# A change to a kernel

A Trainium2 kernel in raw Bass. Each change is traced through the code before it is run; then its result is given, and at the end why.

## The inputs

From the reference program:

~~~python
D_MODEL = 1024
BATCH = 1
SEQ = 256
DEPTH = 2
GRID_W = 64
CTX_LEN = 256
EPS = 1e-6
N_MOD = 9
DN_HEADS = 4
DN_HEAD_DIM = 128
DN_WIDTH = DN_HEADS * DN_HEAD_DIM
CONV_WIDTH = 3
DN_CHUNK = 64
DIFF_HEADS = 4
DIFF_QK_DIM = 64
DIFF_V_DIM = 2 * DIFF_QK_DIM
DIFF_WIDTH = DIFF_HEADS * DIFF_V_DIM
Q_BLOCK = 128
ROPE_BASE = 10000.0
RET_HEADS = 8
RET_KEY_DIM = D_MODEL // RET_HEADS
RET_VALUE_DIM = 2 * RET_KEY_DIM
RET_V_WIDTH = RET_HEADS * RET_VALUE_DIM
RET_CHUNK = 64
D_FF = 2816
N_AB_LAYERS = (DEPTH + 1) // 2
N_RET_LAYERS = DEPTH // 2
AB_SIZES = [DN_WIDTH] * 4 + [2 * DN_HEADS] * 2 + [DIFF_WIDTH] * 3
AB_IN = sum(AB_SIZES)
RET_SIZES = [RET_HEADS * RET_KEY_DIM] * 2 + [RET_V_WIDTH] * 2
RET_IN = sum(RET_SIZES)
kernel_name = "hybrid_deltanet_diffattn_retention_macaron_dit"
F32 = jnp.float32
~~~

The reference program's inputs, by name, type and shape:

~~~text
x: float32 [1, 256, 1024]
c: float32 [1, 1024]
ctx: float32 [1, 256, 1024]
c_ctx: float32 [1024]
ada_w: float32 [2, 1024, 9216]
ada_b: float32 [2, 9216]
norm_w: float32 [2, 3, 1024]
final_norm_w: float32 [1024]
ffn_w_in: float32 [2, 2, 1024, 5632]
ffn_w_out: float32 [2, 2, 2816, 1024]
ab_w_in: float32 [1, 1024, 3600]
ab_conv_w: float32 [1, 3, 1536]
dn_A_log: float32 [1, 2, 4]
dn_dt_bias: float32 [1, 2, 4]
dn_norm_w: float32 [1, 128]
diff_lambda: float32 [1, 4, 64]
diff_subln_w: float32 [1, 128]
ab_w_out: float32 [1, 1024, 1024]
ret_w_in: float32 [1, 1024, 6144]
ret_decay_logit: float32 [1, 2, 8]
ret_w_out: float32 [1, 2048, 1024]
~~~

## The kernel

This version passes the check below. Parts that the changes do not touch are left out, as marked.

~~~python
import math
import numpy as np
import concourse.bass as bass
from concourse import mybir
F32 = mybir.dt.float32
F32R = mybir.dt.float32r
BF16 = mybir.dt.bfloat16
ALU = mybir.AluOpType
ACT = mybir.ActivationFunctionType
AX = mybir.AxisListType
P = 128
D = 1024
KD = D // P
SEQ = 256
T = 2 * SEQ
NT = T // P
# ... lines 17 to 23 left out
CTX, LAT = slice(0, SEQ), slice(SEQ, T)
NEG = -1.0e30
LEVELS = 7
C_ID, C_ONE, C_TRIF, C_TRIB, C_CUTF, C_CUTB, C_ROTD, C_ROTR = range(8)
C_COSD, C_SIND = 8 * P, 8 * P + SEQ
NCONST = 8 * P + 2 * SEQ
def constants():
# ... lines 31 to 46 left out
    inv = f32(10000.0) ** (-np.arange(0, axis, 2, dtype=f32) / f32(axis))
# ... lines 48 to 68 left out
class Tally:
    def __init__(self, sem):
        self.sem, self.n, self.i, self.k = sem, 0, 0, 0
    def inc(self, instruction, by=1):
        instruction.then_inc(self.sem, by)
        self.n += by
    def now(self):
        return self.n + self.i * self.k
    def enter(self, i, k):
        self.i, self.k, self.at = i, k, self.n
    def wait_by(self, eng):
        eng.wait_ge(self.sem, self.now())
    def leave(self, rounds):
        assert self.n - self.at == self.k, (self.n, self.at, self.k)
        self.n = self.at + rounds * self.k
# ... lines 84 to 86 left out
def build(nc, a):
    sems = {}
    def sem(name):
        if name not in sems:
            sems[name] = nc.alloc_semaphore(name)
        return sems[name]
# ... lines 93 to 95 left out
    def put(name, shape, dt=F32, at=None):
        size = int(np.prod(shape[1:])) * (2 if dt == BF16 else 4)
        if at is None:
            at = cursor[0]
            cursor[0] += (size + 31) // 32 * 32
            assert cursor[0] <= end, (name, cursor[0], end)
        return nc.alloc_sbuf_tensor_at(name, shape, dt, offset=at), at
    x, _ = put("x", [P, KD, T])
    h_hi, at_h = put("h_hi", [P, KD, T], F32R)
    h_lo, _ = put("h_lo", [P, KD, T], F32R)
    w_raw = [put(f"w_raw{i}", [P, 2048])[0] for i in range(2)]
    w_hi, w_lo = [None, None], [None, None]
    w_hi[0], at_ring = put("w_hi0", [P, 2048], F32R)
    w_lo[0], _ = put("w_lo0", [P, 2048], F32R)
    w_hi[1], _ = put("w_hi1", [P, 2048], F32R)
# ... lines 111 to 117 stand in the diff
    prod, at_prod = put("prod", [P, 2, T])
    const, _ = put("const", [P, NCONST])
    mcol, _ = put("mcol", [P, 2, NADA])
    mbias, _ = put("mbias", [P, NADA])
    norm_g, _ = put("norm_g", [P, 7, KD])
    mod, _ = put("mod", [P, 6, 3, 2, KD])
    mod_tmp, _ = put("mod_tmp", [P, 2, KD])
    conv_w, _ = put("conv_w", [P, 12, 3])
    vecs, _ = put("vecs", [P, 8])
    gate_in, _ = put("gate_in", [P, 2, 32])
    small, _ = put("small", [P, 512])
    hid_hi, _ = put("hid_hi", [P, FA, T], F32R, at=at_r)
    hid_lo, _ = put("hid_lo", [P, FA, T], F32R, at=at_r + FA * T * 4)
    ada0, _ = put("ada0", [P, KD, D], at=at_r)
    c_cols = small[:, 440:440 + 2 * KD]
    KB = 1024
    dn, _ = put("dn", [P, 4, DNH, T], at=at_r)
    df, _ = put("df", [P, 3 * DFH, T], at=at_r + 32 * KB)
    df_v, _ = put("df_v", [P, NT, DFH, P], at=at_r + 56 * KB)
    df_o, _ = put("df_o", [P, NT, DFH, P], at=at_r + 64 * KB)
    k_tok, _ = put("k_tok", [P, NT, DNH, P], at=at_r + 32 * KB)
    v_tok, _ = put("v_tok", [P, NT, DNH, P], at=at_r + 40 * KB)
    dn_sq, _ = put("dn_sq", [P, 2, DNH, T], at=at_r + 48 * KB)
    gram_t, delta_t, sys_t, cut_t, inv_n, inv_t, xbuf, v_new, state, k_stage = ([None, None] for _ in range(10))
    spots = [at_r + 48 * KB + 2 * KB * i for i in range(8)] + [at_h + 2 * KB * i for i in range(12)]
    for d in range(2):
        for buf, name in ((delta_t, "decay_t"), (gram_t, "qk_t"), (sys_t, "sys_t"), (cut_t, "cut_t"),
                          (inv_n, "inv"), (inv_t, "inv_t"), (xbuf, "xbuf"), (v_new, "v_new"),
                          (state, "state"), (k_stage, "k_stage")):
            buf[d], _ = put(f"{name}{d}", [P, DNH, P], at=spots.pop(0))
    levels, _ = put("levels", [P, 2 * LEVELS * P], at=at_r + 64 * KB)
    dn_o, _ = put("dn_o", [P, NT, DNH, P], at=at_r + 16 * KB)
    y_dn, _ = put("y_dn", [P, DNH, T], at=at_r)
    o_sq, _ = put("o_sq", [P, NT * DNH, P], at=at_r + 8 * KB)
    df_sq, _ = put("df_sq", [P, NT * DFH, P], at=at_r)
    y_df, _ = put("y_df", [P, DFH, T], at=at_h + 24 * KB)
    rq, _ = put("rq", [P, RH, SEQ], at=at_r)
    rk, _ = put("rk", [P, RH, T], at=at_r + 8 * KB)
    rv, _ = put("rv", [P, NT, 2 * D], at=at_r + 24 * KB)
    rg, _ = put("rg", [P, 16, SEQ], at=at_r + 56 * KB)
    ry_hi, _ = put("ry_hi", [P, 16, SEQ], F32R, at=at_r + 56 * KB)
    ry_lo, _ = put("ry_lo", [P, 16, SEQ], F32R, at=at_r + 8 * KB)
    rc, _ = put("rc", [P, 12 * SEQ], at=at_ada)
    r_decay = [put(f"r_decay{i}", [P, 4 * SEQ], at=at_h + 4 * KB * i)[0] for i in range(2)]
    r_back = [put(f"r_back{i}", [P, 4 * SEQ], at=at_h + (8 + 4 * i) * KB)[0] for i in range(2)]
    r_probs = [put(f"r_probs{i}", [P, 4 * SEQ], at=at_h + (16 + 4 * i) * KB)[0] for i in range(2)]
    r_kst = [put(f"r_kst{i}", [P, T], at=at_h + (24 + 2 * i) * KB)[0] for i in range(2)]
    r_square, _ = put("r_square", [P, 2 * SEQ], at=at_h + 28 * KB)
    ps = nc.alloc_psum_tensor("ps", [P, 8, 512], F32)
    NRM = 4
    def c_(i):
        return const[:, i * P:(i + 1) * P]
    ident, ones = c_(C_ID), c_(C_ONE)
# ... lines 171 to 187 left out
    def tiles(key, t0):
        return lambda r: a[key][bass.ds(t0 + r, 1)].rearrange("a p n -> (a p) n")
    ffn_runs(0)
    run("diff", 6, 2048, tiles("w_ab", 0))
    run("ab", 1, D, lambda r: a["w_ab16"])
    run("conv", 6, 2048, tiles("w_ab", 6))
    run("z", 2, 2048, tiles("w_ab", 12))
    run("about", KD, D, tiles("w_ab_out", 0))
# ... lines 196 to 207 left out
        _, s0, n, _, _ = R[name]
# ... lines 209 to 230 left out
    acc_free = sem("acc_free")
    silu_done = sem("silu_done")
    hidden_hi = sem("hidden_hi")
    hidden_lo = sem("hidden_lo")
# ... lines 235 to 241 stand in the diff
    shifted = sem("shifted")
    h_hi_done = sem("h_hi_done")
    h_lo_done = sem("h_lo_done")
    ada_ready = [sem(f"ada_ready{i}") for i in range(2)]
    ada_dot = sem("ada_dot")
    loaded = sem("loaded")
    c_silu = sem("c_silu")
    norms = ["n00", "n01", "n02", "n10", "n11", "n12", "fin"]
    chunks_before = {n: KD * i for i, n in enumerate(norms)}
# ... lines 251 to 257 left out
    ADA_SHIFT = KD
    ADA_START = 2 * KD
    c_loaded, x_loaded = sem("c_loaded"), sem("x_loaded")
    ada0_ready, ada0_done = [sem(f"ada0_ready{k}") for k in range(KD)], sem("ada0_done")
    def sp_program(sp):
# ... lines 263 to 269 left out
        for dst, key in ((mbias[:], "mbias"), (norm_g[:], "norm_g"), (conv_w[:], "conv_w"),
                         (vecs[:, 0:1], "dn_norm"), (vecs[:, 1:2], "subln")):
# ... lines 272 to 274 left out
        sp.dma_start(small[:, 0:16], a["ret_decay"][0, :].partition_broadcast(P)).then_inc(loaded, 16)
        sp.dma_start(small[:, 64:320], a["lam"][0, :].partition_broadcast(P)).then_inc(loaded, 16)
# ... lines 277 to 296 left out
        sp.dma_start(a["out"], x[:, :, LAT]).then_inc(sem("out_stored"), 16)
        sp.wait_ge(sem("out_stored"), 16)
    ADA_BEFORE_DN = ADA_START + 60 + 2
    def pool_program(pool):
        def tile(t, slot, wait=True):
            if wait:
                pool.wait_ge(ada_dot, 2 * t - 2)
            index = t if isinstance(t, int) and t < ADA_SHIFT else t - ADA_START + ADA_SHIFT
# ... lines 305 to 308 left out
        for t in range(2):
            pool.wait_ge(ada_dot, 2 * (ADA_SHIFT - 1 + t))
            tile(ADA_START + t, t, wait=False)
        with pool.Fori(0, (ADA_BEFORE_DN - ADA_START - 2) // 2) as i:
            for b in range(2):
                tile(ADA_START + 2 + 2 * i + b, b)
# ... lines 315 to 320 left out
    def split_hi(act, s, slot, elems, deferred=False):
        act.wait_ge(raw_ready[slot], 8 * (s - slot) + 16)
        if not (isinstance(s, int) and s < 2):
            act.wait_ge(step_done, s - 1)
        act.activation(w_hi[slot][:, 0:elems], w_raw[slot][:, 0:elems], ACT.Copy).then_inc(hi_ready, 1)
    def act_up(act, name, cols):
        u0 = ups_before[name]
        n = cols.stop - cols.start
        def body(s, slot, r, ahead):
            act.wait_ge(step_done, s + 1)
            act.activation(sil[:, slot, 0:n], ps[:, 2 * slot, cols], ACT.Silu).then_inc(silu_done, 1)
            if ahead:
                split_hi(act, s + 2, slot, ahead)
            act.wait_ge(acc_free, s + 3)
            act.activation(hid_hi[:, bass.ds(r, 1), cols].rearrange("p a n -> p (a n)"), prod[:, slot, 0:n],
# ... lines 336 to 342 left out
    def act_square(act, norm, r, slot, cols):
        n = cols.stop - cols.start
        if not (isinstance(r, int) and chunks_before[norm] + r < 2):
            act.wait_ge(ssq_done, chunks_before[norm] + r - 1)
        act.activation(prod[:, slot, 0:n], x[:, bass.ds(r, 1), cols].rearrange("p a n -> p (a n)"),
                       ACT.Square).then_inc(sq_ready, 1)
    warm_root, _ = put("warm_root", [P, 1])
    warmed = sem("warmed")
    def act_down_norm(act, name, norm, cols):
        s0 = R[name][1]
        def body(s, slot, r, ahead):
            if ahead:
                split_hi(act, s + 2, slot, ahead)
            if isinstance(r, int) and r == KD - 1:
                act.activation(warm_root[:], vecs[:, 2:3], ACT.Sqrt).then_inc(warmed, 1)
            act.wait_ge(acc_free, s + 3)
            act_square(act, norm, r, slot, cols)
        walk(act, name, body)
# ... lines 361 to 367 stand in the diff
        def one(c, b):
            act.wait_ge(normed, base_c + c + 1)
            if not (isinstance(c, int) and base_c + c < 2):
                act.wait_ge(h_lo_done, base_c + c - 1)
            for st, cols in live(norm):
                last = act.activation(sil[:, b, cols], prod[:, b, cols], ACT.Identity,
                                      bias=mod[:, k, 1, st, bass.ds(c, 1)], scale=mod[:, k, 0, st, bass.ds(c, 1)])
            last.then_inc(shifted, 1)
            act.wait_ge(shifted, base_c + c + 1)
            cols = streams_of(norm)
            act.activation(h_hi[:, bass.ds(c, 1), cols].rearrange("p a n -> p (a n)"), sil[:, b, cols],
# ... lines 379 to 384 left out
    def streams_of(norm):
        return slice(live(norm)[0][1].start, T)
    def live(norm):
        return ((1, LAT),) if norm in ("n12", "fin") else ((0, CTX), (1, LAT))
    ALL = slice(0, T)
    def scalar_program(act):
        act.wait_ge(c_loaded, 48)
        act.activation(c_cols, c_cols, ACT.Silu).then_inc(c_silu, 1)
        act.activation(silu_c[:], silu_c[:], ACT.Silu).then_inc(c_silu, 1)
        act.wait_ge(sem("eps_set"), 1)
# ... lines 395 to 400 stand in the diff
        split_hi(act, 1, 1, ELEMS[1])
        act_modulate(act, "n00")
        act_up(act, "up0a", ALL)
        act_plain(act, "down0a")
        act_up(act, "up0b", ALL)
        act_down_norm(act, "down0b", "n01", ALL)
        act_root(act, "n01", 0, 1.0 / D)
        act_modulate(act, "n01")
        act_ab(act)
        act_down_norm(act, "about", "n02", ALL)
        act_root(act, "n02", 0, 1.0 / D)
        act_modulate(act, "n02")
# ... lines 413 to 415 left out
        act_down_norm(act, "down1b", "n10", ALL)
        act_root(act, "n10", 0, 1.0 / D)
        act_modulate(act, "n10")
# ... lines 419 to 421 left out
        act_down_norm(act, "down2b", "n11", ALL)
        act_root(act, "n11", 0, 1.0 / D)
        act_modulate(act, "n11")
        act_ret(act)
        act_down_norm(act, "retout", "n12", LAT)
        act_root(act, "n12", 2, 1.0 / D)
        act_modulate(act, "n12")
        act_up(act, "up3a", LAT)
        act_plain(act, "down3a")
        act_up(act, "up3b", LAT)
        act_down_norm(act, "down3b", "fin", LAT)
        act_root(act, "fin", 2, 1.0 / D)
    order_v = Tally(sem("vector_order"))
# ... lines 435 to 438 left out
    def ada_tile(dve, t, slot):
        dve.wait_ge(ada_ready[slot], 8 * ((t if isinstance(t, int) and t < ADA_SHIFT else t - ADA_START + ADA_SHIFT) - slot) + 16)
        for st in range(2):
            if not (isinstance(t, int) and t == 0 and st == 0):
                dve.wait_ge(ada_dot, 2 * t + st)
            dve.scalar_tensor_tensor(out=ada_product[:], in0=ada_w[:, slot, :], scalar=1.0, in1=silu_c[:, st, :],
                                     op0=ALU.mult, op1=ALU.mult, accum_out=mcol[:, st, bass.ds(t, 1)]) \
               .then_inc(ada_dot, 1)
    ada_next = [0]
    def dve_up(dve, name, cols, ada):
        u0, t0 = ups_before[name], ada_next[0]
        n = cols.stop - cols.start
        def body(s, slot, r, ahead):
            dve.wait_ge(silu_done, u0 + r + 1)
            if not (isinstance(r, int) and u0 + r < 2):
                dve.wait_ge(hidden_lo, u0 + r - 1)
            dve.tensor_tensor(prod[:, slot, 0:n], sil[:, slot, 0:n], ps[:, 2 * slot + 1, cols], ALU.mult) \
               .then_inc(acc_free, 1)
# ... lines 457 to 459 left out
            dve.tensor_tensor(hid_lo[:, bass.ds(r, 1), cols].rearrange("p a n -> p (a n)"), prod[:, slot, 0:n],
                              hid_hi[:, bass.ds(r, 1), cols].rearrange("p a n -> p (a n)").bitcast(F32),
                              ALU.subtract).then_inc(hidden_lo, 1)
            for q in range(ada):
                ada_tile(dve, t0 + ada * r + q, (t0 + q) % 2)
        walk(dve, name, body, skip=2)
        ada_next[0] += ada * R[name][2]
    def dve_down(dve, name, norm_gate, streams, ada):
        k, t0 = norms.index(norm_gate), ada_next[0]
        def body(s, slot, r, ahead):
            dve.wait_ge(step_done, s + 1)
            for st, cols in streams:
                xc = x[:, bass.ds(r, 1), cols].rearrange("p a n -> p (a n)")
                last = dve.scalar_tensor_tensor(out=xc, in0=ps[:, 2 * slot, cols],
                                                scalar=mod[:, k, 2, st, bass.ds(r, 1)], in1=xc,
                                                op0=ALU.mult, op1=ALU.add)
            last.then_inc(acc_free, 1)
            if ahead:
                split_lo(dve, s + 2, slot, ahead)
            if ada:
                ada_tile(dve, t0 + r, (t0 + slot + R[name][1]) % 2)
        walk(dve, name, body)
        ada_next[0] += R[name][2] if ada else 0
    def dve_mod(dve, norm):
        k = norms.index(norm)
        t = 3 * KD * k
        def bias(m):
            return over(mbias[:, t + m * KD:t + (m + 1) * KD], 2)
        dve.wait_ge(ada_dot, 2 * (t + 3 * KD)) if norm != "n00" else None
        order_v.inc(dve.tensor_tensor(mod_tmp[:], mcol[:, :, t + KD:t + 2 * KD], bias(1), ALU.add))
        order_v.wait_by(dve)
        order_v.inc(dve.scalar_tensor_tensor(out=mod[:, k, 0], in0=mod_tmp[:], scalar=1.0,
                                             in1=over(norm_g[:, k, :], 2), op0=ALU.add, op1=ALU.mult))
        dve.tensor_tensor(mod[:, k, 1], mcol[:, :, t:t + KD], bias(0), ALU.add).then_inc(mod_ready, 1)
        order_v.wait_by(dve)
    def dve_gate(dve, norm):
        k = norms.index(norm)
        t = 3 * KD * k + 2 * KD
        dve.wait_ge(ada_dot, 2 * (t + KD))
        order_v.inc(dve.tensor_tensor(mod_tmp[:], mcol[:, :, t:t + KD], over(mbias[:, t:t + KD], 2), ALU.add))
        order_v.wait_by(dve)
# ... lines 501 to 516 stand in the diff
        dve.wait_ge(mod_ready, norms.index(norm) + 1)
        def flat(ap, c):
            return ap[:, bass.ds(c, 1), cols].rearrange("p a n -> p (a n)")
# ... lines 520 to 526 stand in the diff
               .then_inc(h_lo_done, 1)
        normalise(0, 0)
        normalise(1, 1)
        with dve.Fori(0, (KD - 2) // 2) as i:
# ... lines 531 to 536 left out
    BOTH = ((0, CTX), (1, LAT))
    ONLY = ((1, LAT),)
    def vector_program(dve):
        dve.memset(vecs[:, 2:3], EPS).then_inc(sem("eps_set"), 1)
        for slot in range(2):
            dve.memset(sil[:, slot], 0.0).then_inc(acc_free, 1)
        dve.wait_ge(c_silu, 2)
        for t in range(ADA_SHIFT):
            ada_tile(dve, t, t % 2)
        dve.wait_ge(x_loaded, 32)
        dve_rstd(dve, "n00", 0)
# ... lines 548 to 550 left out
        order_v.inc(dve.tensor_scalar(vecs[:, 1:2], vecs[:, 1:2], 1.0 - LAMBDA_INIT, None, ALU.mult))
        dve.wait_ge(ada0_done, 1)
        dve.tensor_copy(mcol[:, :, ADA_SHIFT:ADA_START],
                        ps[:, 5, 0:2 * KD].rearrange("p (n s) -> p s n", s=2)).then_inc(ada_dot, 2 * KD)
        ada_next[0] = ADA_START
        dve.wait_ge(ada_dot, 2 * ADA_START)
        dve_mod(dve, "n00")
        dve_modulate(dve, "n00")
        dve_up(dve, "up0a", ALL, 2)
        dve_gate(dve, "n00")
        dve_down(dve, "down0a", "n00", BOTH, 1)
        dve_up(dve, "up0b", ALL, 2)
        dve_down(dve, "down0b", "n00", BOTH, 1)
        dve_mod(dve, "n01")
        dve_rstd(dve, "n01", 0)
        dve_modulate(dve, "n01")
        dve_ab(dve)
        dve_gate(dve, "n01")
        dve_down(dve, "about", "n01", BOTH, 0)
        dve_mod(dve, "n02")
        dve_rstd(dve, "n02", 0)
        dve_modulate(dve, "n02")
        dve_gate(dve, "n02")
        dve_up(dve, "up1a", ALL, 2)
        dve_down(dve, "down1a", "n02", BOTH, 1)
        dve_up(dve, "up1b", ALL, 2)
        dve_down(dve, "down1b", "n02", BOTH, 1)
        dve_mod(dve, "n10")
        dve_rstd(dve, "n10", 0)
        dve_modulate(dve, "n10")
        dve_gate(dve, "n10")
        dve_up(dve, "up2a", ALL, 0)
        dve_down(dve, "down2a", "n10", BOTH, 1)
        dve_up(dve, "up2b", ALL, 0)
        dve_down(dve, "down2b", "n10", BOTH, 0)
        dve_mod(dve, "n11")
        dve_rstd(dve, "n11", 0)
        dve_modulate(dve, "n11")
        dve_ret(dve)
        dve_gate(dve, "n11")
        dve_down(dve, "retout", "n11", ONLY, 0)
        dve_mod(dve, "n12")
        dve_rstd(dve, "n12", 2)
        dve_modulate(dve, "n12")
        dve_gate(dve, "n12")
        dve_up(dve, "up3a", LAT, 0)
        dve_down(dve, "down3a", "n12", ONLY, 0)
        dve_up(dve, "up3b", LAT, 0)
        dve_down(dve, "down3b", "n12", ONLY, 0)
        dve_rstd(dve, "fin", 2)
# ... lines 601 to 607 stand in the diff
            hi = w_hi[slot][:, off + k * P:off + (k + 1) * P]
            lo = w_lo[slot][:, off + k * P:off + (k + 1) * P]
            pe.matmul(out, lo, rhs_hi(k), start=first and k == 0, stop=False)
            pe.matmul(out, hi, rhs_lo(k), start=False, stop=False)
            mm = pe.matmul(out, hi, rhs_hi(k), start=False, stop=last and k == nk - 1)
        return mm
    def pe_ready(pe, s):
        pe.wait_ge(lo_ready, s + 1)
        pe.wait_ge(acc_free, s + 1)
    def pair_products(pe, s, slot, cols, norm=None):
        pe_ready(pe, s)
        for k in range(KD if norm else 0):
            pe.wait_ge(h_lo_done, chunks_before[norm] + k + 1)
            for u in range(2):
                mm = products(pe, ps[:, 2 * slot + u, cols], slot, u * D + k * P, 1, lambda _: h_hi[:, k, cols],
                              lambda _: h_lo[:, k, cols], k == 0, k == KD - 1)
        for u in range(0 if norm else 2):
            mm = products(pe, ps[:, 2 * slot + u, cols], slot, u * D, KD,
                          lambda k: h_hi[:, k, cols], lambda k: h_lo[:, k, cols])
        mm.then_inc(step_done, 1)
    def pe_pairs(pe, name, cols, norm=None):
        def body(s, slot, r, ahead):
            pair_products(pe, s, slot, cols, norm if isinstance(r, int) and r == 0 else None)
# ... lines 631 to 641 stand in the diff
        def body(s, slot, r, ahead):
            pe_ready(pe, s)
            if up and isinstance(r, int) and r == 0:
                pe.wait_ge(hidden_lo, up - 1)
            off = s
            for k in range(nk):
                if up and isinstance(r, int) and r == 0 and k == nk - 1:
                    pe.wait_ge(hidden_lo, up)
                if ready and isinstance(r, int) and r == 0:
# ... lines 651 to 655 left out
                mm = pe.matmul(ps[:, 2 * slot, cols], whi, hi(k), start=False, stop=k == nk - 1)
            mm.then_inc(step_done, 1)
            if norm and not (isinstance(r, int) and r == 0):
                pe_ssq(pe, norm, r - 1, 1 - slot, t0)
# ... lines 660 to 668 stand in the diff
            pe_pairs(pe, name, cols, norm=of if part == "a" else None)
            pe_down(pe, f"down{j}{part}", nf, lambda k: hid_hi[:, k, cols], lambda k: hid_lo[:, k, cols], cols,
                    norm=norm if part == "b" else None, up=ups_before[name] + nf, t0=t0)
    def tensor_program(pe):
        pe.wait_ge(x_loaded, 32)
        for r in range(KD):
            pe_ssq(pe, "n00", r, r % 2, 0)
        pe.wait_ge(c_silu, 1)
        for k in range(KD):
            pe.wait_ge(ada0_ready[k], 16)
            for n in range(KD):
                mm = pe.matmul(ps[:, 5, 2 * n:2 * n + 2], ada0[:, k, n * P:(n + 1) * P],
# ... lines 681 to 703 stand in the diff
    ab_turned, ab_placed = sem("ab_turned"), sem("ab_placed")
    gates, _ = put("gates", [P, 12, 32])
    ab_tok, G_Y, G_ABS, G_EXP, G_S, G_S2, G_POLY, G_OUT = (gates[:, n, :] for n in range(8))
    log_decay, beta, g_tmp = gates[:, 8, :], gates[:, 9, :], gates[:, 10, :]
    ab_raw, _ = put("ab_raw", [P, NT, 16])
    qk_inv = small[:, 460:492].rearrange("p (w t h) -> p w t h", w=2, t=NT)
    qk_root = small[:, 16:48].rearrange("p (w t h) -> p w t h", w=2, t=NT)
    dsm, _ = put("dsm", [P, 2, 6, 4])
    la_stage, _ = put("la_stage", [P, 2, 4])
    attn_s, _ = put("attn_s", [P, 6])
    attn_n, _ = put("attn_n", [P, 2, 12])
    at_probs = [put(f"at_probs{i}", [P, 2, T], at=at_r + 4 * KB * i)[0] for i in range(2)]
    at_mixed = [put(f"at_mixed{i}", [P, T], at=at_r + (8 + 2 * i) * KB)[0] for i in range(2)]
    at_turned = [put(f"at_turned{i}", [P, T], at=at_r + (12 + 2 * i) * KB)[0] for i in range(2)]
    abs_ready, exp_ready = sem("abs_ready"), sem("exp_ready")
    def dve_softplus(dve, y, out, n, use):
        ab, ex, s, s2, p = (g[:, 0:n] for g in (G_ABS, G_EXP, G_S, G_S2, G_POLY))
        order_v.inc(dve.tensor_scalar(ab, y, -1.0, None, ALU.mult))
        order_v.wait_by(dve)
        dve.tensor_tensor(ab, ab, y, ALU.max).then_inc(abs_ready, 1)
        dve.wait_ge(exp_ready, use)
        order_v.inc(dve.tensor_scalar(s, ex, 2.0, None, ALU.add))
        order_v.wait_by(dve)
        order_v.inc(dve.reciprocal(s2, s))
        order_v.wait_by(dve)
        order_v.inc(dve.tensor_tensor(s, ex, s2, ALU.mult))
        order_v.wait_by(dve)
        order_v.inc(dve.tensor_tensor(s2, s, s, ALU.mult))
        order_v.wait_by(dve)
        order_v.inc(dve.tensor_scalar(p, s2, 1.0 / 17.0, None, ALU.mult))
        for term in range(7, 0, -1):
            order_v.wait_by(dve)
            order_v.inc(dve.scalar_tensor_tensor(out=p, in0=p, scalar=1.0 / (2 * term + 1), in1=s2,
                                                 op0=ALU.add, op1=ALU.mult))
        order_v.wait_by(dve)
        order_v.inc(dve.scalar_tensor_tensor(out=p, in0=p, scalar=1.0, in1=s, op0=ALU.add, op1=ALU.mult))
        order_v.inc(dve.tensor_scalar(ab, y, 0.0, None, ALU.max))
        order_v.wait_by(dve)
        order_v.inc(dve.scalar_tensor_tensor(out=out, in0=p, scalar=2.0, in1=ab, op0=ALU.mult, op1=ALU.add))
        order_v.wait_by(dve)
    def act_softplus(act, n, use):
        act.wait_ge(abs_ready, use)
        act.activation(G_EXP[:, 0:n], G_ABS[:, 0:n], ACT.Exp, scale=-1.0).then_inc(exp_ready, 1)
# ... lines 747 to 754 left out
    def pe_diff(pe):
        pe.wait_ge(acc_free, S_DIFF_END + 2)
# ... lines 757 to 805 left out
    def act_diff(act):
# ... lines 807 to 812 left out
        for n in range(len(ATTN) + 2):
            if n < len(ATTN):
# ... lines 815 to 818 left out
                for m in range(2):
                    last = act.activation(at_probs[n % 2][:, m, 0:nk], ps[:, 2 * (n % 2) + m, 0:nk], ACT.Exp,
                                          bias=st[:, 2 + m:3 + m], scale=0.125, accum_out=st[:, 4 + m:5 + m])
                last.then_inc(probs_done, 1)
# ... lines 823 to 833 left out
    def dve_diff(dve):
# ... lines 835 to 848 left out
        for m in range(2):
            last = dve.tensor_tensor(sil[:, 0, m * 64:(m + 1) * 64],
# ... lines 851 to 853 left out
        dve.tensor_reduce(attn_s[:, 0:2], sil[:, 0, 0:128].rearrange("p (m d) -> p m d", m=2), AX.X, ALU.add) \
           .then_inc(lam_sum, 1)
        dve.wait_ge(lam_exp, 1)
        order_v.inc(dve.tensor_tensor(attn_s[:, 4:5], attn_s[:, 3:4], attn_s[:, 2:3], ALU.subtract))
        order_v.wait_by(dve)
        order_v.inc(dve.tensor_scalar(attn_s[:, 5:6], attn_s[:, 4:5], LAMBDA_INIT, None, ALU.subtract))
        order_v.wait_by(dve)
        for n in range(len(ATTN) + 1):
            if n >= 1:
                nk, st, probs, mixed = ATTN[n - 1][2], attn_n[:, (n - 1) % 2], at_probs[(n - 1) % 2], at_mixed[(n - 1) % 2]
                dve.wait_ge(probs_done, n)
                order_v.inc(dve.reciprocal(st[:, 6:8], st[:, 4:6]))
# ... lines 866 to 868 left out
                order_v.inc(dve.tensor_tensor(st[:, 8:9], st[:, 7:8], attn_s[:, 5:6], ALU.mult))
                order_v.inc(dve.tensor_scalar(mixed[:, 0:nk], probs[:, 0, 0:nk], st[:, 6:7], None, ALU.mult))
# ... lines 871 to 873 left out
            if n < len(ATTN):
                nk, st = ATTN[n][2], attn_n[:, n % 2]
                dve.wait_ge(scores_done, n + 1)
                order_v.inc(dve.tensor_reduce(st[:, 0:2], ps[:, 2 * (n % 2):2 * (n % 2) + 2, 0:nk], AX.X, ALU.max))
                order_v.wait_by(dve)
                dve.tensor_scalar(st[:, 2:4], st[:, 0:2], -0.125, None, ALU.mult).then_inc(max_done, 1)
    conv_center, conv_out = sem("conv_center"), sem("conv_out")
# ... lines 881 to 887 left out
    def act_conv(act):
        def body(s, slot, r, ahead):
            act.wait_ge(step_done, s + 1)
            if not (isinstance(r, int) and r == 0):
                act.wait_ge(conv_out, r)
            for u in range(2):
                act.activation(prod[:, u, :], ps[:, 2 * slot + u, :], ACT.Copy,
# ... lines 895 to 898 left out
            act.wait_ge(acc_free, s + 3)
            act.activation(dnf[:, bass.ds(2 * r, 2), :], prod[:], ACT.Silu).then_inc(conv_out, 1)
        walk(act, "conv", body, skip=2)
        act.wait_ge(conv_out, 6)
# ... lines 903 to 915 stand in the diff
            for side, (dst, src, tap) in enumerate(((slice(1, SEQ), slice(0, SEQ - 1), 0), (slice(0, SEQ - 1), slice(1, SEQ), 2))):
                for u in range(2):
                    out = prod[:, u, :].rearrange("p (a t) -> p a t", a=2)[:, :, dst]
                    tap_w = conv_w[:, bass.ds(2 * r + u, 1), tap:tap + 1].rearrange("p a b -> p (a b)")
                    last = dve.scalar_tensor_tensor(
                        out=out, in0=ps[:, 2 * slot + u, :].rearrange("p (a t) -> p a t", a=2)[:, :, src],
                        scalar=tap_w, in1=out, op0=ALU.mult, op1=ALU.add)
                if side == 0:
                    order_v.inc(last)
                    order_v.wait_by(dve)
            last.then_inc(acc_free, 1)
# ... lines 927 to 929 left out
        def z_body(s, slot, r, ahead):
            dve.wait_ge(step_done, s + 1)
            dve.wait_ge(conv_out, 6 + r)
            dve.tensor_copy(prod[:], ps[:, 2 * slot:2 * slot + 2, :]).then_inc(acc_free, 1)
            split_lo(dve, s + 2, slot, ahead)
            if r == 0:
                dve.wait_ge(qk_rooted, 1)
                dve.reciprocal(qk_inv[:], qk_root[:]).then_inc(qk_inverse, 1)
                dve.wait_ge(qk_inverse, 1)
                order_v.inc(dve.tensor_scalar(qk_inv[:, 0], qk_inv[:, 0], P ** -0.5, None, ALU.mult))
# ... lines 940 to 945 left out
    def pe_turn_ab16(pe):
        pe.wait_ge(acc_free, S_AB + 3)
        for t in range(NT):
            mm = pe.transpose(ps[:, 7, t * P:(t + 1) * P], sil[:, 1, t * P:(t + 1) * P], ident)
        mm.then_inc(ab_turned, 1)
    def dve_ab16(dve):
        dve.wait_ge(step_done, S_AB + 1)
        dve.tensor_copy(sil[:, 1], ps[:, 2 * (S_AB % 2), :]).then_inc(acc_free, 1)
# ... lines 954 to 957 left out
    def act_gate_exps(act):
        act_softplus(act, 32, 1)
# ... lines 960 to 963 left out
    def dve_gates(dve):
# ... lines 965 to 973 left out
        dve.reciprocal(beta, g_tmp).then_inc(gates_ready, 1)
# ... lines 975 to 978 left out
    def act_df_norm(act):
# ... lines 980 to 983 left out
        act.activation(df_stat[1], df_stat[0], ACT.Sqrt, bias=vecs[:, 2:3], scale=1.0 / P).then_inc(df_rooted, 1)
# ... lines 985 to 1001 left out
    def act_turn_df(act):
        for t in range(NT):
            act.wait_ge(df_turned, t + 1)
            act.activation(y_df[:, :, t * P:(t + 1) * P], ps[:, (7, 4)[t % 2], :].rearrange("p (h d) -> p h d", h=4),
                           ACT.Copy, scale=vecs[:, 1:2]).then_inc(df_placed, 1)
    def pe_qk_sums(pe):
        pe.wait_ge(qk_squared, 1)
        for w in range(2):
            for t in range(NT):
                for h in range(DNH):
                    col = 16 * w + 4 * t + h
                    mm = pe.matmul(ps[:, NRM, col:col + 1], dn_sq[:, w, h, t * P:(t + 1) * P], ones[:, 0:1],
                                   start=col == 0, stop=True, skip_group_check=True)
        mm.then_inc(qk_summed, 1)
    def pe_turn_kv(pe):
        pe.wait_ge(acc_free, S_Z_END + 2)
        pe.wait_ge(qk_inverse, 1)
        for t in range(NT):
# ... lines 1020 to 1023 left out
            for h in range(DNH):
                mm = pe.transpose(ps[:, t % 2, h * P:(h + 1) * P], dn[:, 1, h, tt], ident)
            mm.then_inc(k_turned, 1)
            for h in range(DNH):
                mm = pe.transpose(ps[:, 2 + t % 2, h * P:(h + 1) * P], dn[:, 2, h, tt], ident)
# ... lines 1029 to 1032 left out
    def pe_turn_back(pe, t):
# ... lines 1034 to 1036 left out
        for h in range(DNH):
            mm = pe.transpose(ps[:, 5 + t % 2, h * P:(h + 1) * P], k_tok[:, t, h, :], ident)
        mm.then_inc(k_back, 1)
    def act_turn_kv(act):
        act_turn_df(act)
        act.dma_start(levels[:], a["levels"]).then_inc(levels_ready, 16)
        for t in range(NT + 1):
            if t < NT:
                act.wait_ge(v_turned_dn, t + 1)
                act.activation(v_tok[:, t].rearrange("p h d -> p (h d)"), ps[:, 2 + t % 2, :], ACT.Copy) \
                   .then_inc(v_tok_done, 1)
            if t:
# ... lines 1049 to 1054 stand in the diff
            dve.tensor_tensor(k_tok[:, t], ps[:, t % 2, :].rearrange("p (h d) -> p h d", h=4),
                              spread(qk_inv[:, 1, t, :], P), ALU.mult).then_inc(k_tok_done, 1)
        for d in range(2):
            dve.memset(state[d][:], 0.0).then_inc(sem("state_zero"), 1)
# ... lines 1059 to 1061 left out
    DVE_ST = stages(["CUT", "DSUB", "SYS", "QKM", "M0", "T0", "U0", "M1"]
                    + [f"{n}{l + 1 if n == 'M' else l}" for l in range(1, LEVELS - 1) for n in ("M", "T", "U")]
# ... lines 1064 to 1186 left out
    def dve_deltanet(dve):
        dve.wait_ge(levels_ready, 16)
        with dve.Fori(0, 2) as stream:
            for b in range(2):
# ... lines 1191 to 1193 left out
                for d in range(2):
                    s = dsm[:, d]
                    need(dve, dn_act, ACT_ST, d, it, "EL")
                    for h in range(DNH):
                        last = dve.scalar_tensor_tensor(out=delta_t[d][:, h, :], in0=bank4(0, d)[:, h, :],
                                                        scalar=s[:, 0, h:h + 1], in1=c_(CUTS[d]),
                                                        op0=ALU.subtract, op1=ALU.min)
                    last.then_inc(dn_dve[d], 1)
                    dve.tensor_tensor(s[:, 2], bank4(0, d)[:, :, LAST[d]], s[:, 0], ALU.subtract).then_inc(dn_dve[d], 1)
                for d in range(2):
                    need(dve, dn_act, ACT_ST, d, it, "DEC")
                    need(dve, dn_pe, PE_ST, d, it, "QK")
                    for h in range(DNH):
                        last = dve.scalar_tensor_tensor(out=sys_t[d][:, h, :], in0=bank4(2, d)[:, h, :],
                                                        scalar=beta_of(d, h), in1=delta_t[d][:, h, :],
                                                        op0=ALU.mult, op1=ALU.mult)
                    last.then_inc(dn_dve[d], 1)
# ... lines 1211 to 1213 left out
                for d in range(2):
                    need(dve, dn_pe, PE_ST, d, it, "X0")
                    dve.tensor_tensor(inv_n[d][:], over(ident, 4), bank4(0, d), ALU.subtract).then_inc(dn_dve[d], 1)
                    dve.tensor_tensor(inv_t[d][:], over(ident, 4), cut_t[d][:], ALU.subtract).then_inc(dn_dve[d], 1)
# ... lines 1218 to 1245 left out
                for d in range(2):
# ... lines 1247 to 1255 left out
                    for h in range(DNH):
                        last = dve.scalar_tensor_tensor(out=state[d][:, h, :], in0=state[d][:, h, :],
                                                        scalar=dsm[:, d, 4, h:h + 1], in1=bank4(3, d)[:, h, :],
                                                        op0=ALU.mult, op1=ALU.add)
                    last.then_inc(dn_dve[d], 1)
# ... lines 1261 to 1274 left out
    def act_merge(act):
# ... lines 1276 to 1279 left out
        act.activation(warm_root[:], vecs[:, 2:3], ACT.Sqrt).then_inc(warmed, 1)
# ... lines 1281 to 1285 left out
        act.activation(o_stat[1], o_stat[0], ACT.Sqrt, bias=vecs[:, 2:3], scale=1.0 / P).then_inc(o_rooted, 1)
# ... lines 1287 to 1354 left out
    def dve_ab(dve):
        def body(s, slot, r, ahead):
            dve.wait_ge(step_done, s + 1)
            dve.tensor_copy(df[:, bass.ds(2 * r, 2), :], ps[:, 2 * slot:2 * slot + 2, :]).then_inc(acc_free, 1)
# ... lines 1359 to 1372 left out
    tables_ready, decays_ready = sem("tables_ready"), sem("decays_ready")
    lg, _ = put("lg", [P, 32])
    rs, _ = put("rs", [P, 2, 6])
# ... lines 1376 to 1395 left out
    def pool_retention(pool):
        pool.wait_ge(ada_dot, 2 * NADA)
# ... lines 1398 to 1405 left out
    def pe_rotate(pe, s, slot, r):
        pe.wait_ge(acc_free, s + 3)
        pe.matmul(ps[:, 5 + slot, :], c_(C_ROTR), sil[:, slot, :], start=True, stop=True).then_inc(rrot, 1)
    def pe_ret(pe):
        def lagged(name, cols, follow):
            s0, n = R[name][1], R[name][2]
            def body(s, slot, r, ahead):
                pair_products(pe, s, slot, cols, "n11" if name == "retq" and isinstance(r, int) and r == 0 else None)
                if not (isinstance(r, int) and r == 0):
# ... lines 1415 to 1417 left out
        lagged("retq", LAT, lambda s, slot, r: pe_rotate(pe, s, slot, r))
        lagged("retk", ALL, lambda s, slot, r: pe_rotate(pe, s, slot, r))
        def turn_v(s, slot, r):
            pe.wait_ge(acc_free, s + 3)
            if not (isinstance(r, int) and r == 0):
# ... lines 1423 to 1425 left out
            for u in range(2):
                for t in range(NT):
                    mm = pe.transpose(ps[:, 5 + t // 2, (t % 2) * 256 + u * P:(t % 2) * 256 + (u + 1) * P],
                                      sil[:, u, t * P:(t + 1) * P], ident)
            mm.then_inc(v_turned, 1)
        lagged("retv", ALL, turn_v)
        pe_pairs(pe, "retg", LAT)
        pe.wait_ge(acc_free, S_RG + 8 + 2)
        def body(h, b, has):
# ... lines 1435 to 1453 left out
            if has(-1):
                pe.wait_ge(r_scaled, h)
                for f in range(2):
                    for qt in range(2):
                        mm = pe.transpose(ps[:, 7 - b, f * 256 + qt * P:f * 256 + (qt + 1) * P],
                                          prod[:, 1 - b, qt * 256 + f * P:qt * 256 + (f + 1) * P], ident)
                mm.then_inc(r_turned, 1)
        head_slots(pe, body)
    def act_ret(act):
        act_plain(act, "retq")
        act_plain(act, "retk")
        def v_body(s, slot, r, ahead):
            if ahead:
                split_hi(act, s + 2, slot, ahead)
            if not (isinstance(r, int) and r == 0):
                place_v(r - 1)
        def place_v(r):
# ... lines 1471 to 1475 left out
        def g_body(s, slot, r, ahead):
            if ahead:
                split_hi(act, s + 2, slot, ahead)
            act.wait_ge(acc_free, s + 3)
            act.activation(rg[:, bass.ds(2 * r, 2), :], sil2[0 if slot == S_RG % 2 else 1], ACT.Silu) \
               .then_inc(g_placed, 1)
        walk(act, "retg", g_body)
        act_softplus(act, 16, 2)
        act.wait_ge(decays_ready, 1)
        act.wait_ge(tables_ready, 16)
        def body(h, b, has):
            if has(1):
                if has(-1):
                    act.wait_ge(r_weighed, h)
                lf, lb = lg[:, bass.ds(h + 1, 1)], lg[:, bass.ds(9 + h, 1)]
# ... lines 1491 to 1498 left out
            if has(0):
# ... lines 1500 to 1504 left out
                for qt in range(2):
                    last = act.activation(r_square[:, qt * 256:(qt + 1) * 256], ps[:, 4 + b, qt * 256:(qt + 1) * 256],
                                          ACT.Square, accum_out=rs[:, b, qt:qt + 1])
                last.then_inc(r_squared, 1)
                act.wait_ge(r_squared, h + 1)
                act.activation(rs[:, b, 2:4], rs[:, b, 0:2], ACT.Sqrt, bias=vecs[:, 2:3], scale=1.0 / 256) \
                   .then_inc(r_rooted, 1)
        head_slots(act, body)
    def dve_ret(dve):
        def rope(r, slot, out, total):
            dve.wait_ge(rrot, total + r + 1)
            dve.tensor_tensor(prod2[slot], ps[:, 5 + slot, :].rearrange("p (a t) -> p a t", a=2), over(SIN_R, 2), ALU.mult)
            order_v.inc(dve.tensor_tensor(out, sil2[slot], over(COS_R, 2), ALU.mult))
# ... lines 1518 to 1521 left out
        def k_out(r):
            return rk[:, bass.ds(2 * r, 2), LAT]
        dve.wait_ge(tables_ready, 16)
        for name, out, total in (("retq", q_out, 0), ("retk", k_out, 4)):
            s0, n = R[name][1], R[name][2]
            def body(s, slot, r, ahead):
# ... lines 1528 to 1530 left out
                dve.tensor_copy(sil2[slot], ps[:, 2 * slot:2 * slot + 2, LAT]).then_inc(acc_free, 1)
                if ahead:
                    split_lo(dve, s + 2, slot, ahead)
                if r >= 1:
                    rope(r - 1, 1 - slot, out(r - 1), total)
            for r in range(n):
                s = s0 + r
                body(s, s % 2, r, ELEMS[s + 2])
            rope(n - 1, (s0 + n - 1) % 2, out(n - 1), total)
        def v_body(s, slot, r, ahead):
            dve.wait_ge(step_done, s + 1)
            if not (isinstance(r, int) and r == 0):
                dve.wait_ge(v_turned, r)
            else:
                dve.wait_ge(rroped, 8)
            dve.tensor_copy(sil[:], ps[:, 2 * slot:2 * slot + 2, :]).then_inc(acc_free, 1)
# ... lines 1547 to 1549 left out
        def g_body(s, slot, r, ahead):
            dve.wait_ge(step_done, s + 1)
            if isinstance(r, int) and r == 0:
                dve.wait_ge(v_turned, 8)
            if not (isinstance(r, int) and r < 2):
                dve.wait_ge(g_placed, r - 1)
            dve.tensor_copy(sil2[0 if slot == S_RG % 2 else 1], ps[:, 2 * slot:2 * slot + 2, LAT]).then_inc(acc_free, 1)
            if ahead:
                split_lo(dve, s + 2, slot, ahead)
        walk(dve, "retg", g_body, skip=2)
        order_v.inc(dve.tensor_scalar(G_Y[:, 0:16], small[:, 0:16], -1.0, None, ALU.mult))
        order_v.wait_by(dve)
        dve_softplus(dve, G_Y[:, 0:16], lg[:, 16:32], 16, 2)
        dve.tensor_scalar(lg[:, 0:16], lg[:, 16:32], -1.0, None, ALU.mult).then_inc(decays_ready, 1)
        def body(h, b, has):
            if has(-1):
                r = rs[:, 1 - b]
                dve.wait_ge(r_rooted, h)
                dve.reciprocal(r[:, 4:6], r[:, 2:4]).then_inc(r_inverse, 1)
                dve.wait_ge(r_inverse, h)
                for qt in range(2):
                    last = dve.tensor_scalar(prod[:, 1 - b, qt * 256:(qt + 1) * 256],
                                             ps[:, 5 - b, qt * 256:(qt + 1) * 256], r[:, 4 + qt:5 + qt], None, ALU.mult)
                last.then_inc(r_scaled, 1)
# ... lines 1574 to 1660 left out
~~~

## The check

Each version is built for the chip and then run in the instruction-level simulator with its race detector on. The run must end, and the outputs must be finite and agree with the reference within bounds. A version can fail by a data race, a semaphore race, a deadlock, NaN or inf, wrong values, a read of memory that it has not written, or a refusal by the build. The simulator fills memory that was never written with NaN and refuses most reads of bytes that still belong to an earlier tile.

## Change 1, to the kernel above

~~~diff
--- before.py
+++ after.py
@@ -111,7 +111,8 @@
     w_lo[1], _ = put("w_lo1", [P, 2048], F32R)
     ada_w, at_ada = put("ada_w", [P, 2, D])
     silu_c, _ = put("silu_c", [P, 2, D])
-    ada_product, _ = put("ada_product", [P, D], BF16)
+    ada_product, at_scratch = put("ada_product", [P, D], BF16)
+    rstd, _ = put("rstd", [P, T], at=at_scratch)
     at_r = cursor[0]
     cursor[0] += 72 * 1024
     sil, at_sil = put("sil", [P, 2, T])
@@ -235,7 +236,6 @@
     sq_ready = sem("sq_ready")
     ssq_done = sem("ssq_done")
     root_done = sem("root_done")
-    diag_done = sem("diag_done")
     rstd_done = sem("rstd_done")
     mod_ready = sem("mod_ready")
     normed = sem("normed")
@@ -361,7 +361,7 @@
     def act_root(act, norm, t0, scale):
         k = norms.index(norm)
         act.wait_ge(ssq_done, chunks_before[norm] + KD)
-        act.activation(small[:, 320 + 16 * k + t0:320 + 16 * k + NT], ps[:, NRM, t0:NT], ACT.Sqrt, bias=vecs[:, 2:3],
+        act.activation(rstd[:, t0 * P:T], ps[:, NRM, t0 * P:T], ACT.Sqrt, bias=vecs[:, 2:3],
                        scale=scale).then_inc(root_done, 1)
     def act_modulate(act, norm):
         k, base_c = norms.index(norm), chunks_before[norm]
@@ -395,6 +395,7 @@
         act.wait_ge(x_loaded, 32)
         for r in range(KD):
             act_square(act, "n00", r, r % 2, ALL)
+        act.wait_ge(ada_dot, 2 * ADA_SHIFT)
         act_root(act, "n00", 0, 1.0 / D)
         act.wait_ge(loaded, 16 * RESIDENT)
         split_hi(act, 0, 0, ELEMS[0])
@@ -501,16 +502,8 @@
         order_v.inc(dve.tensor_scalar(mod[:, k, 2], mod_tmp[:], 1.0 if k % 3 == 1 else 0.5, None, ALU.mult))
         order_v.wait_by(dve)
     def dve_rstd(dve, norm, t0):
-        k = norms.index(norm)
-        root = small[:, 320 + 16 * k:320 + 16 * k + NT]
-        inv = small[:, 328 + 16 * k:328 + 16 * k + NT]
-        dve.wait_ge(root_done, k + 1)
-        dve.wait_ge(acc_free, 2)
-        order_v.inc(dve.reciprocal(inv[:, t0:NT], root[:, t0:NT]))
-        order_v.wait_by(dve)
-        for t in range(t0, NT):
-            last = dve.tensor_scalar(sil[:, 0, t * P:(t + 1) * P], ident, inv[:, t:t + 1], None, ALU.mult)
-        last.then_inc(diag_done, 1)
+        dve.wait_ge(root_done, norms.index(norm) + 1)
+        dve.reciprocal(rstd[:, t0 * P:T], rstd[:, t0 * P:T]).then_inc(rstd_done, 1)
     def dve_modulate(dve, norm):
         base_c, cols = chunks_before[norm], streams_of(norm)
         dve.wait_ge(rstd_done, norms.index(norm) + 1)
@@ -520,7 +513,7 @@
         def normalise(c, b):
             if not (isinstance(c, int) and base_c + c < 2):
                 dve.wait_ge(shifted, base_c + c - 1)
-            dve.tensor_tensor(prod[:, b, cols], flat(x, c), ps[:, NRM, cols], ALU.mult).then_inc(normed, 1)
+            dve.tensor_tensor(prod[:, b, cols], flat(x, c), rstd[:, cols], ALU.mult).then_inc(normed, 1)
         def lo_part(c, b):
             dve.wait_ge(h_hi_done, base_c + c + 1)
             dve.tensor_tensor(flat(h_lo, c), sil[:, b, cols], flat(h_hi, c).bitcast(F32), ALU.subtract) \
@@ -601,7 +594,7 @@
         dve.wait_ge(rstd_done, len(norms))
         for c in range(KD):
             last = dve.scalar_tensor_tensor(out=x[:, c, LAT], in0=x[:, c, LAT], scalar=norm_g[:, 6, c:c + 1],
-                                            in1=ps[:, NRM, LAT], op0=ALU.mult, op1=ALU.mult)
+                                            in1=rstd[:, LAT], op0=ALU.mult, op1=ALU.mult)
         last.then_inc(sem("out_ready"), 1)
     def products(pe, out, slot, off, nk, rhs_hi, rhs_lo, first=True, last=True):
         for k in range(nk):
@@ -631,11 +624,8 @@
         walk(pe, name, body, skip=2)
     def pe_ssq(pe, norm, r, slot, t0):
         pe.wait_ge(sq_ready, chunks_before[norm] + r + 1)
-        off = t0 * P
-        for t in range(t0, NT):
-            mm = pe.matmul(ps[:, NRM, t:t + 1], prod[:, slot, t * P - off:(t + 1) * P - off], ones[:, 0:1],
-                           start=isinstance(r, int) and r == 0 and t == t0,
-                           stop=isinstance(r, int) and r == KD - 1, skip_group_check=True)
+        mm = pe.matmul(ps[:, NRM, t0 * P:T], ones, prod[:, slot, 0:T - t0 * P], start=isinstance(r, int) and r == 0,
+                       stop=isinstance(r, int) and r == KD - 1)
         mm.then_inc(ssq_done, 1)
     def pe_down(pe, name, nk, hi, lo, cols, norm=None, up=None, t0=0, ready=None):
         s0 = R[name][1]
@@ -660,9 +650,6 @@
         walk(pe, name, body, skip=2)
         if norm:
             pe_ssq(pe, norm, KD - 1, (s0 + KD - 1) % 2, t0)
-    def pe_rstd(pe, norm, t0):
-        pe.wait_ge(diag_done, norms.index(norm) + 1)
-        pe.matmul(ps[:, NRM, t0 * P:T], ones, sil[:, 0, t0 * P:T], start=True, stop=True).then_inc(rstd_done, 1)
     def pe_ffn(pe, j, cols, of, norm, t0):
         for part, nf in (("a", FA), ("b", FB)):
             name = f"up{j}{part}"
@@ -681,23 +668,16 @@
                                c_cols[:, 2 * k:2 * k + 2], start=k == 0 and n == 0, stop=k == KD - 1,
                                skip_group_check=True)
         mm.then_inc(ada0_done, 1)
-        pe_rstd(pe, "n00", 0)
         pe_ffn(pe, 0, ALL, "n00", "n01", 0)
-        pe_rstd(pe, "n01", 0)
         pe_ab(pe)
         pe_down(pe, "about", KD, lambda k: h_hi[:, k, :], lambda k: h_lo[:, k, :], ALL, norm="n02",
                 ready=lambda k: pe.wait_ge(y_lo_done, k + 1))
-        pe_rstd(pe, "n02", 0)
         pe_ffn(pe, 1, ALL, "n02", "n10", 0)
-        pe_rstd(pe, "n10", 0)
         pe_ffn(pe, 2, ALL, "n10", "n11", 0)
-        pe_rstd(pe, "n11", 0)
         pe_ret(pe)
         pe_down(pe, "retout", 16, lambda k: ry_hi[:, k, :], lambda k: ry_lo[:, k, :], LAT, norm="n12", t0=2,
                 ready=lambda k: pe.wait_ge(r_lo, k // 2 + 1))
-        pe_rstd(pe, "n12", 2)
         pe_ffn(pe, 3, LAT, "n12", "fin", 2)
-        pe_rstd(pe, "fin", 2)
     dnf = dn[:].rearrange("p a h t -> p (a h) t")
     S_AB = R["ab"][1]
     S_Z_END = R["about"][1]
@@ -903,13 +883,15 @@
         act.activation(dn_sq[:], dn[:, 0:2], ACT.Square).then_inc(qk_squared, 1)
         def z_body(s, slot, r, ahead):
             split_hi(act, s + 2, slot, ahead)
-            act.wait_ge(acc_free, s + 3)
-            act.activation(dnf[:, 12 + 2 * r:14 + 2 * r, :], prod[:], ACT.Silu).then_inc(conv_out, 1)
             if r == 0:
+                act.wait_ge(acc_free, s + 3)
+                act_silu_z(act, 0)
                 act.wait_ge(qk_summed, 1)
                 act.activation(qk_root[:].rearrange("p w t h -> p (w t h)"), ps[:, NRM, 0:32], ACT.Sqrt,
                                bias=vecs[:, 2:3]).then_inc(qk_rooted, 1)
         walk(act, "z", z_body)
+    def act_silu_z(act, r):
+        act.activation(dnf[:, 12 + 2 * r:14 + 2 * r, :], prod[:], ACT.Silu).then_inc(conv_out, 1)
     def dve_conv(dve):
         def body(s, slot, r, ahead):
             dve.wait_ge(conv_center, 2 * r + 2)
@@ -1049,6 +1031,8 @@
                 act.wait_ge(k_back, t)
                 act.activation(dn[:, 1, :, (t - 1) * P:t * P],
                                ps[:, 6 - t % 2, :].rearrange("p (h d) -> p h d", h=4), ACT.Copy).then_inc(k_feat_done, 1)
+        act.wait_ge(acc_free, S_Z_END + 2)
+        act_silu_z(act, 1)
     def dve_turn_kv(dve):
         for t in range(NT):
             dve.wait_ge(k_turned, t + 1)
~~~

### Trace

1. The hunks, in order.
 - `rstd` [P, T] F32 is placed at `at_scratch`, the offset of `ada_product` [P, D] BF16.
 - Semaphore `diag_done` goes.
 - `act_root` writes `rstd[:, t0*P:T]` from PSUM bank 4 (`NRM`) instead of a few columns of `small`.
 - `scalar_program` gains `act.wait_ge(ada_dot, 2 * ADA_SHIFT)` before the first root.
 - `dve_rstd` becomes an in-place reciprocal of `rstd`, incrementing `rstd_done`.
 - `normalise` and the final scaling read `rstd` instead of bank 4.
 - `pe_ssq` becomes one matmul with `ones` as stationary operand into `ps[:, 4, t0*P:T]`.
 - `pe_rstd` and its calls go.
 - The z SiLU is split: r=0 stays in `z_body`, and r=1 moves to the end of `act_turn_kv`.

2. Sizes: `ada_product` is 1024 x 2 = 2048 bytes; `rstd` is 512 x 4 = 2048 bytes. The two cover exactly the same bytes, and the cursor does not grow. No space question arises. The placement makes every `ada_tile` write and every `rstd` access share memory.

3. `pe_ssq`, ALL: `prod[:, slot, 0:512]` moves through `ones` 128x128, writing 512 fp32 columns, exactly one 2 KiB bank. At r=0 `start` is true, at r=1..7 it accumulates, at r=7 it stops. With t0=2 the output is columns 256..511 and the moving operand is `prod[:, slot, 0:256]`, which `act_square` fills with n=256. Every output row holds the sum over partitions, so no diagonal broadcast is needed. The operands are F32 in SBUF and the output is PSUM, legal. `ssq_done` still rises once per r. The arithmetic holds.

4. `act_root` to `dve_rstd`: ACT waits `ssq_done >= chunks_before + 8`, reads bank 4, writes `rstd`, and raises `root_done`. DVE waits `root_done >= k+1`, takes the reciprocal in place, and raises `rstd_done`. `dve_modulate` waits `rstd_done >= k+1` before its `normalise` reads; the final scaling waits `rstd_done >= 7`. Each norm adds one to `root_done` and one to `rstd_done`, so the counts agree, and columns written are the columns read (LAT with t0=2). The chain from root to reader is closed.

5. Does the in-place form collide with bank 4's later users? The next `start=True` into bank 4 for n01 depends on squares of the updated x, which come after whole FFN products built from the n00 modulation. Since that modulation needs `rstd_done` for n00, the n00 read of bank 4 by ACT is finished first.

6. First norm, shared bytes: DVE runs `for t in range(ADA_SHIFT): ada_tile(dve, t, t % 2)`, t=0..7, two increments each, so `ada_dot` reaches 16. ACT waits `ada_dot >= 16` before the n00 root. Every earlier write of `ada_product` has therefore completed. Could the new wait deadlock? Those tiles need `c_silu >= 2`, which ACT raises at its start, and Pool's loads, which wait only on `ada_dot`. The next increment, `2 * KD`, follows `dve_rstd` on DVE, so the value stays at 16 until the root is done. Closed by the added wait.

7. After n00, `dve_modulate` reads `rstd` and then `dve_up(..., 2)` starts overwriting the bytes through `ada_tile`. Both are on DVE. In addition, the first up step waits `silu_done`, which needs products of `h_lo` made from the last normalised chunk, so those reads are complete.

8. Next the n01 root. `dve_down(dve, "down0b", "n00", BOTH, 1)` has ada=1. Last round, r=7, on DVE: the two updates of x, `last.then_inc(acc_free, 1)`, then `split_lo(dve, s + 2, slot, ahead)` where there is one ahead, then `ada_tile(dve, t0 + 7, ...)`, with two `scalar_tensor_tensor` instructions whose `out=ada_product[:]`. These come after the `acc_free` increment.

9. ACT over the same round: `act_down_norm` at r=7 waits `acc_free >= s+3`, runs `act_square`, raises `sq_ready`. PE's `pe_ssq(pe, norm, KD - 1, ...)` waits `sq_ready`, issues its matmul, raises `ssq_done`. ACT then runs `act_root(act, "n01", 0, 1.0 / D)`, waiting only `ssq_done >= 8 + 8 = 16`, and writes `rstd[:, 0:512]`.

10. Is there anything in that path which waits for the last `ada_tile`? Its own increment goes to `ada_dot`. ACT's only printed wait on `ada_dot` is `2 * ADA_SHIFT` before n00, already met at 16. `sq_ready` and `ssq_done` descend from the `acc_free` increment, which precedes that tile on DVE. Could Pool carry it to ACT? Before the `n01` root, Pool waits on `ada_dot` only to reload `ada_w`; its `ada_ready` is consumed by DVE. `dve_mod("n01")` waits `ada_dot >= 2*(t+3*KD)`, but on DVE, after the tile, and it raises `mod_ready` that `act_root` does not await. The suspicion stays open: ACT's write of `rstd` and DVE's write of the same 2048 bytes have no order.

11. Timing: after `acc_free`, DVE has up to one split of thousands of elements, then two 1024-element products, while ACT has a 512-element square, PE a matmul, ACT the root. The windows can overlap or the tile can land last, which would corrupt `rstd` before `dve_rstd` reads it. Independently of timing, the Trainium skill's architecture page states that engines run in parallel and synchronise only through semaphores, so no implicit order exists.

12. Recurrence: the same shape stands at `down1b` before n10 (ada=1). For `about`, `down2b`, `retout` and `down3b` ada is 0, so no tile is in flight at the end of the preceding down.

13. Moved z SiLU: DVE's z r=1 copy waits `conv_out >= 7`, given by the r=0 SiLU in `z_body`. The moved one waits `acc_free >= S_Z_END + 2`, so the copy is complete. It reads `prod` and writes `dnf[:, 14:16]`, raising `conv_out` to 8. Whether a printed-out reader or overwriter of `prod` falls between is in left-out lines. No fault is shown here.

14. Weighing: arithmetic, counts and the first norm hold. The unordered pair of step 10, `ada_product` written by DVE against `rstd` written by ACT at the end of `down0b`, exists on every schedule and should be reported by the race detector. It comes before any comparison of values. The forecast is a data race.

Verdict before the run: it fails with a data race (chance of passing: 4 in 100).

### Result

The version failed with a data race.

~~~text
RaceCondition: Single-core race (core 0)
WRITE(rstd_61) without proper synchronization with prior op WRITE(ada_product_60) which is DVE instruction #279, but this WRITE is only synchronized with DVE instructions through #276.
Prior Instruction I-4357 : DVE TensorScalarPtr wait:S[ada_dot]>=151 out=[dt.bfloat16@ada_product_60_set:[[1024, 128], [1, 1024]], dt.float32@mcol_65_set+219:[[288, 128], [1, 1]]] in=[dt.float32@ada_w_58_set+1024:[[2048, 128], [1, 1024]], 1, dt.float32@silu_c_59_set+1024:[[2048, 128], [1, 1024]]] op0=AluOpType.mult reverse0=False op1=AluOpType.mult reverse1=False apply_transpose=False is_tensor_scalar_addr=False is_scalar_tensor_tensor=True is_tensor_tensor_scan=False negate_second_output=False  update:S[ada_dot]++1
Current Instruction I-1385 : ACT Activation wait:S[ssq_done]>=16 out=[dt.float32@rstd_61_set:[[512, 128], [1, 512]]] in=[dt.float32@ps_set+2048:[[4096, 128], [1, 512]], dt.float32@vecs_71_set+2:[[8, 128], [1, 1]], 0.0009765625, 0] func=ActivationFunctionType.Sqrt  update:S[root_done]++1
~~~

## Trying a fix

Step 10 found this fault. ACT's `rstd` write waits only for `ssq_done` >= 16, covering DVE through #276; #279 is tile 75 of `down0b`, which waits for `ada_dot` >= 151 and writes `ada_product` in the same bytes. Step 12's `down1b` has the same slip before `n10`.

~~~diff
--- before.py
+++ after.py
@@ -406,4 +406,5 @@
         act_up(act, "up0b", ALL)
         act_down_norm(act, "down0b", "n01", ALL)
+        act.wait_ge(ada_dot, 2 * (ADA_START + 60))
         act_root(act, "n01", 0, 1.0 / D)
         act_modulate(act, "n01")
@@ -416,4 +417,5 @@
         act_up(act, "up1b", ALL)
         act_down_norm(act, "down1b", "n10", ALL)
+        act.wait_ge(ada_dot, 2 * (ADA_START + 120))
         act_root(act, "n10", 0, 1.0 / D)
         act_modulate(act, "n10")
~~~

Each of the first two feed-forward pairs adds 2 * 22 + 16 = 60 tiles, so the waits are for 152 and 272, the exact counts after `down0b` and `down1b`. The tiles need nothing from the coming root, and later increments follow it, so neither deadlock nor a semaphore race is expected. Tiles of `down2a` precede later `acc_free` increments that order the `n11` root. The main risk is a hidden fault in the moved z SiLU, whose neighbours are partly left out. Chance of passing: 77 in 100.

The patched version passed the check.

The run confirms that the waits for 152 and 272 order the last tiles before the `n01` and `n10` roots; the patched version was not run on a chip. It cures the fault and keeps the whole change, giving up only the overlap of those roots with the last tile. No run tested the `n10` wait alone, so the need for it is not shown by a run, though the printed lines show the same missing order there. The exact counts also rest on left-out lines: those that set `FA` and `FB`, and, for 272, those of `dve_ab`, which must add no tile. The message's wait for 151 in the last tile of `down0b` bears out only the 152. The forecast's worry about the moved z SiLU did not show as a failure.

## Why change 1 failed

Where two engines share bytes and at least one of them writes, a semaphore path must lead to the later access from something that proves the earlier one complete, such as its own increment or that of a later compute instruction on its in-order engine. The rule comes from the message, which counts DVE instructions in order, and from the Trainium skill's architecture page, cited in step 11. Before the change `act_root` wrote columns of `small`, and `ada_product` had bytes of its own, written by DVE alone.

A chip would be open to harm too: a late product would overwrite `rstd` before the reciprocal. Not run on a chip.

The trace in hindsight. Steps 8 to 10 decided it, and step 12 found the twin, which the patched version also mends. Step 13 left the moved z SiLU open because of left-out lines; the patched version keeps that move and passes the check, so no fault showed there in the simulator. Step 6's account of Pool's loads also rested partly on left-out lines.

To carry over. When a new buffer is placed over another engine's scratch, find the scratch's last access before each reuse and check that the new writer's wait descends from something that proves that access complete, such as its own increment or that of a later compute instruction on the same in-order engine, and not only from an earlier increment there.
